# A change to a kernel

A Trainium2 kernel in raw Bass. Each change is traced through the code before it is run; then its result is given, and at the end why.

## The inputs

From the reference program:

~~~python
D_MODEL = 1024
BATCH = 1
SEQ = 512
DEPTH = 2
GRID_W = 64
CTX_LEN = 256
N_MIXERS = 3
N_MOD = 9
EPS = 1e-6
ROPE_BASE = 10000.0
D_FF = 128 * ((8 * D_MODEL + 3 * 128 - 1) // (3 * 128))
MLA_HEADS = D_MODEL // 128
MLA_NOPE = 128
MLA_ROPE = 64
MLA_V = 128
MLA_Q_RANK = 3 * D_MODEL // 8
MLA_KV_RANK = D_MODEL // 4
Q_BLOCK = 128
RET_HEADS = D_MODEL // 256
RET_DK = 256
RET_DV = 512
RET_CHUNK = 128
S5_GROUP = 16
S5_GROUPS = D_MODEL // S5_GROUP
S5_STATE = 64
S5_CHUNK = 128
DT_MIN = 1e-3
DT_MAX = 1e-1
N_MLA = (DEPTH + N_MIXERS - 1) // N_MIXERS
N_RET = (DEPTH + N_MIXERS - 2) // N_MIXERS
N_S5 = (DEPTH + N_MIXERS - 3) // N_MIXERS
kernel_name = 'hybrid_mla_retention_s5_dit'
~~~

The reference program's inputs, by name, type and shape:

~~~text
x: float32 [1, 512, 1024]
c: float32 [1, 1024]
ctx: float32 [1, 256, 1024]
c_ctx: float32 [1024]
ada_w: float32 [2, 1024, 9216]
ada_b: float32 [2, 9216]
norm_g: float32 [2, 3, 1024]
ffn_w_in: float32 [2, 2, 1024, 5632]
ffn_w_out: float32 [2, 2, 2816, 1024]
mla_w_in: float32 [1, 1024, 704]
mla_q_norm: float32 [1, 384]
mla_kv_norm: float32 [1, 256]
mla_w_uq: float32 [1, 384, 1536]
mla_w_ukv: float32 [1, 256, 2048]
mla_q_gain: float32 [1, 192]
mla_k_gain: float32 [1, 192]
mla_w_o: float32 [1, 1024, 1024]
ret_w_in: float32 [1, 1024, 6144]
ret_log1m_gamma: float32 [1, 2, 4]
ret_gn_gain: float32 [1, 2048]
ret_w_o: float32 [1, 2048, 1024]
s5_lam_re: float32 [0, 2, 64, 64]
s5_lam_im: float32 [0, 2, 64, 64]
s5_log_dt: float32 [0, 2, 64]
s5_b_re: float32 [0, 2, 64, 64, 16]
s5_b_im: float32 [0, 2, 64, 64, 16]
s5_c_re: float32 [0, 2, 64, 16, 64]
s5_c_im: float32 [0, 2, 64, 16, 64]
s5_d: float32 [0, 1024]
s5_glu_w: float32 [0, 1024, 2048]
s5_glu_b: float32 [0, 2048]
~~~

## The kernel

This version passes the check below. Parts that the changes do not touch are left out, as marked.

~~~python
from contextlib import ExitStack, contextmanager
import numpy as np
import concourse.bass as bass
from concourse import mybir
F32 = mybir.dt.float32
F32R = mybir.dt.float32r
ACT = mybir.ActivationFunctionType
ALU = mybir.AluOpType
AX_X = mybir.AxisListType.X
P = 128
D = 1024
KD = D // P
S, L = 512, 256
T = S + L
D_FF = P * ((8 * D + 3 * P - 1) // (3 * P))
BLOCKS = D_FF // (2 * P)
UNIT = 2048
N_MOD = 9
EPS = 1e-6
HEADS, NOPE, ROPE, DV = 8, 128, 64, 128
# ... lines 21 to 23 left out
FFN_UNITS = 3 * BLOCKS
MLA_PRE_UNITS, MLA_PAIR_UNITS, RET_UNITS = 3, 4, 8
N_UNITS = 4 * FFN_UNITS + MLA_PRE_UNITS + MLA_PAIR_UNITS * PAIRS + RET_UNITS * RET_HEADS
# ... lines 27 to 37 stand in the diff
A_BANKS = (1, 4, 6)
B_BANKS = (2, 5, 3, 5)
W_BANKS = (0, 3, 2, 5)
FIRST_CTX = ((2, 0, 5, L), (6, 0, 7, L))
# ... lines 42 to 53 stand in the diff
        self.n, self.i, self.per = {}, None, {}
    def ahead(self, sem, n):
        k = self.n.get(sem.name, 0) + n
        if self.i is None or not self.per.get(sem.name):
            return k
        return self.i * self.per[sem.name] + k
    def next(self, sem, n=1):
        v = self.ahead(sem, n)
        self.n[sem.name] = self.n.get(sem.name, 0) + n
        return v
    @contextmanager
    def loop(self, eng, times, per):
        before = dict(self.n)
        self.per = {s.name: v for s, v in per.items()}
        with eng.Fori(0, times) as i:
            self.i = i
            yield i
        took = {k: v - before.get(k, 0) for k, v in self.n.items() if v != before.get(k, 0)}
        assert took == self.per, f"an iteration takes {took}"
# ... lines 73 to 79 stand in the diff
        def sem(name):
            return ctx.enter_context(nc.semaphore(name))
        ps = ctx.enter_context(nc.psum_tensor("ps", [P, 8, 512], F32))
        h = sb("h", [P, KD, T])
        xnh = sb("xnh", [P, KD, T], F32R)
        xnl = sb("xnl", [P, KD, T], F32R)
        raw = sb("raw", [P, 2, UNIT])
        wh = sb("wh", [P, 2, UNIT], F32R)
        wl = sb("wl", [P, 2, UNIT], F32R)
# ... lines 89 to 95 stand in the diff
        lg = sb("lg", [P, 5, 8])
        row = sb("row", [P, 3, 2])
        eps = sb("eps", [P, 1])
        table = sb("table", [P, 1])
        def v(name):
# ... lines 101 to 115 stand in the diff
        ckvn = sb("ckvn", [P, 2, 2, T], F32R, mla_mem)
        krr = sb("krr", [P, 2, T], F32R, mla_mem)
# ... lines 118 to 143 left out
        loaded, x_loaded = sem("loaded"), sem("x_loaded")
        raw_full = [sem(f"raw_full{s}") for s in range(2)]
        w_hi = [sem(f"w_hi{s}") for s in range(2)]
# ... lines 147 to 152 stand in the diff
        sq_done, sq_added, ms_full, std_done = sem("sq_done"), sem("sq_added"), sem("ms_full"), sem("std_done")
        rms_ready, rms_full = sem("rms_ready"), sem("rms_full")
        prod_done, xn_hi, xn_ready = sem("prod_done"), sem("xn_hi"), sem("xn_ready")
        glu_full, silu_done, hid_done = sem("glu_full"), sem("silu_done"), sem("hid_done")
        hid_hi, hid_ready = sem("hid_hi"), sem("hid_ready")
        y_full, y_added = sem("y_full"), sem("y_added")
        item_full, item_sq, item_ms, item_std = sem("item_full"), sem("item_sq"), sem("item_ms"), sem("item_std")
        item_inv, item_rms = sem("item_inv"), sem("item_rms")
        item_v, item_swapped, item_rot = sem("item_v"), sem("item_swapped"), sem("item_rot")
        item_hi, item_ready = sem("item_hi"), sem("item_ready")
        v_full, v_hi, v_ready = sem("v_full"), sem("v_hi"), sem("v_ready")
        s_full, max_done, exp_done, p_done = sem("s_full"), sem("max_done"), sem("exp_done"), sem("p_done")
        pt_full, pt_hi, pt_ready = sem("pt_full"), sem("pt_hi"), sem("pt_ready")
# ... lines 166 to 170 left out
        sc_full, sc_val, sc_hi, sc_ready = sem("sc_full"), sem("sc_val"), sem("sc_hi"), sem("sc_ready")
        osum_ready, mu_full, cen_done = sem("osum_ready"), sem("mu_full"), sem("cen_done")
        vsq_done, vsq_added, var_full, rstd_done = sem("vsq_done"), sem("vsq_added"), sem("var_full"), sem("rstd_done")
        g_full, g_silu, g_val, g_hi, g_ready = sem("g_full"), sem("g_silu"), sem("g_val"), sem("g_hi"), sem("g_ready")
        stored = sem("stored")
        def two_tiles(bank):
            return ps[:, bank, :].rearrange("p (t e) -> p t e", t=2)
        def mod_col(layer, which):
            a = (layer * N_MOD + which) * KD
            return mods[:, a:a + KD, :]
        block = ctx.enter_context(nc.Block())
        @block.sync
        def _(sp):
# ... lines 184 to 192 stand in the diff
                    sp.dma_start(raw[:, s, :], weights[bass.ds(i * 2 + (2 + s), 1)].rearrange("u p e -> (u p) e")
                                 ).then_inc(raw_full[s], 16)
            if N_UNITS % 2:
                sp.wait_ge(w_ready[0], c.next(w_ready[0]))
                sp.dma_start(raw[:, 0, :], weights[N_UNITS - 1]).then_inc(raw_full[0], 16)
            c.next(y_added, 1 + 3 * KD * (BLOCKS + 1) + 2 * KD * PAIRS + KD * (2 * RET_HEADS + 1) + KD * (BLOCKS - 1))
            for m in range(KD):
                sp.wait_ge(y_added, c.next(y_added))
                sp.dma_start(out[m], h[:, m, 0:S]).then_inc(stored, 16)
            sp.wait_ge(stored, 16 * KD)
# ... lines 203 to 219 stand in the diff
            c.next(xn_ready, 2 * KD)
# ... lines 221 to 230 stand in the diff
        @block.tensor
        def _(pe):
            c = Count()
            mm = nc.tensor.matmul
            def three(dst, lhs, rhs, first, last, rows=slice(0, P)):
                mm(dst, lhs[1][rows], rhs[0][rows], start=first, stop=False)
                mm(dst, lhs[0][rows], rhs[1][rows], start=False, stop=False)
                return mm(dst, lhs[0][rows], rhs[0][rows], start=False, stop=last)
            def w(s, a, n=P):
                return wh[:, s, a:a + n], wl[:, s, a:a + n]
            def xn(k, a, n):
                return xnh[:, k, a:a + n], xnl[:, k, a:a + n]
# ... lines 243 to 248 left out
            def spread(banks, inv, n_tok, halves=1):
                n, m = n_tok // 4, P // halves
                for i in range(halves):
                    for g in range(4):
                        col = 2 * g + i
# ... lines 254 to 260 left out
            def norm_sums(i, parts=STREAMS):
                t0, n = parts[i]
                pe.wait_ge(sq_added, c.next(sq_added, SUMS))
                quarter_sums(7, L + P * i, ssum[:, t0:t0 + n], n, True, False)
                pe.wait_ge(sq_done, c.next(sq_done, KD))
                quarter_sums(7, L + P * i, act_buf[:, 0, t0:t0 + n], n, False, True).then_inc(ms_full, 1)
            def norm_spread(i, parts=STREAMS):
                n = parts[i][1] // 4
                pe.wait_ge(rms_ready, c.next(rms_ready))
                for g in range(4):
                    ins = mm(ps[:, 6 + i, g * n:g * n + n], quarter[:, 2 * g:2 * g + 1].to_broadcast([P, P]),
                             rms[:, P * i:P * i + n], start=True, stop=True)
                ins.then_inc(rms_full, 1)
            def last_y(y, parts=STREAMS):
                for m in range(KD):
                    if m == 2:
                        pe.wait_ge(y_added, c.ahead(y_added, 0))
                    if m >= 3:
                        pe.wait_ge(y_added, c.next(y_added))
                    y(m, parts[0], A_BANKS[m % 3], 0).then_inc(y_full, 1)
                for m in range(KD):
                    if m == 6:
                        pe.wait_ge(y_added, c.ahead(y_added, 3 + 4))
                    y(m, parts[1], B_BANKS[m // 2], L * (m % 2)).then_inc(y_full, 1)
                    if m == 1:
                        norm_sums(0, parts)
# ... lines 287 to 293 stand in the diff
                    for k in range(KD):
                        if fresh:
                            pe.wait_ge(xn_ready, c.next(xn_ready))
                        ins = three(ps[:, bank, col:col + n], w(s, k * 256 + half * P), xn(k, t0, n), k == 0, k == KD - 1)
                    return ins
                def up(j, s, y_left=None):
                    pe.wait_ge(w_ready[s], c.next(w_ready[s]))
                    pe.wait_ge(hid_done, c.next(hid_done))
                    groups = [(1, 3 * j + 1, 0, STREAMS[0]), (0, 3 * j, 0, STREAMS[0])] + \
                        [(0, 3 * j + 2, 0, STREAMS[1]), (1, 3 * j + 2, L, STREAMS[1])] * (n_streams - 1)
                    for g, (half, bank, col, part) in enumerate(groups):
                        if g == 1 and y_left is not None:
# ... lines 306 to 311 stand in the diff
                    for k in range(KD):
                        pe.wait_ge(xn_ready, c.next(xn_ready))
                        for half, bank in ((1, 1), (0, 0)):
                            three(ps[:, bank, 0:n], w(s0, k * 256 + half * P), xn(k, t0, n), k == 0, k == KD - 1)
                    pe.wait_ge(w_ready[s1], c.next(w_ready[s1]))
                    chain(1, s1, 4, 0, parts[0])
# ... lines 318 to 333 stand in the diff
                    for m in range(KD):
                        if m in (1, 2):
                            pe.wait_ge(hid_done, c.ahead(hid_done, m))
                        if m >= 3:
                            pe.wait_ge(y_added, c.next(y_added))
                        for i, (t0, n) in enumerate(streams):
                            for kk in range(2):
                                ins = three(ps[:, Y_SETS[m % 3][i], 0:n], w(s, kk * D + m * P),
# ... lines 342 to 348 stand in the diff
                    up(1, s1)
                    down(0, s0)
                    up(0, s1, y_left=3)
# ... lines 352 to 354 left out
                pe.wait_ge(w_ready[s0], c.next(w_ready[s0]))
# ... lines 356 to 365 left out
                else:
                    for m in range(KD):
                        if m < 2:
                            pe.wait_ge(y_added, c.ahead(y_added, m - 1))
                        if m >= 3:
                            pe.wait_ge(y_added, c.next(y_added))
# ... lines 372 to 381 stand in the diff
                    for k in range(ks):
                        ins = three(ps[:, sets[n_item % 3][i], 0:n], lhs(k), rhs(k, t0, n), k == 0, k == ks - 1)
                ins.then_inc(item_full, 1)
            def item_sum(bank, at=L, first=True, last=True, mat=ones):
                pe.wait_ge(item_sq, c.next(item_sq))
                quarter_sums(bank, at, sqb, T, first, last, mat).then_inc(item_ms, 1)
# ... lines 388 to 429 left out
            slot = s1
# ... lines 431 to 660 left out
        def _(act):
            c = Count()
            fn = nc.scalar.activation
            def split_hi(s, n=UNIT):
                act.wait_ge(raw_full[s], c.next(raw_full[s], 16))
                fn(wh[:, s, 0:n], raw[:, s, 0:n], ACT.Copy).then_inc(w_hi[s], 1)
            def c_silu():
                act.wait_ge(c_full, c.next(c_full, 16))
                fn(c_act[:], c_act[:], ACT.Silu).then_inc(c_ready, 1)
# ... lines 670 to 677 left out
            def sqrt_table():
                fn(table[:], eps[:], ACT.Sqrt)
# ... lines 680 to 685 left out
            def norm_hi(i, m, layer, k, parts=STREAMS):
                t0, n = parts[i]
                act.wait_ge(prod_done, c.next(prod_done))
                fn(xnh[:, m, t0:t0 + n], act_buf[:, m % 2, t0:t0 + n], ACT.Identity,
                   bias=mod_col(layer, 3 * k)[:, m, (t0 == S):(t0 == S) + 1]).then_inc(xn_hi, 1)
# ... lines 691 to 717 left out
            def ffn(n_streams, slot, after=None, load_c=False, last=False):
                n_tok = (S, T)[n_streams - 1]
                def up(j, par, s, first=False, refill=True):
                    act.wait_ge(glu_full, c.next(glu_full))
                    a, a_at = FIRST_CTX[j][0:2] if first else (3 * j + 2, 0)
# ... lines 723 to 734 left out
                def down(s, refill=True):
                    act.wait_ge(y_full, c.next(y_full, KD))
                    if refill:
                        split_hi(s)
# ... lines 739 to 744 left out
                def body(refill=True):
                    up(0, 1, s0)
                    up(1, 1, s1)
                    down(s0)
                    up(0, 0, s1)
                    up(1, 0, s0, refill=refill)
                    down(s1, refill=refill)
                per = {glu_full: 4, hid_ready: 4, hid_done: 4, y_full: 16, raw_full[0]: 48, raw_full[1]: 48}
# ... lines 753 to 762 left out
                act.wait_ge(hid_ready, c.next(hid_ready, 2))
                c.next(y_added, KD * (BLOCKS - 1))
# ... lines 765 to 792 stand in the diff
                act.wait_ge(item_full, c.next(item_full))
                if n_ready:
# ... lines 795 to 800 left out
                fn(sqb[:, S:T], ps[:, sets[n_item % 3][1], 0:L], ACT.Square).then_inc(item_sq, 1)
# ... lines 802 to 832 left out
            slot = s1
            tiles = [(hh, q) for hh in range(2) for q in (4, 5, 0, 1, 2, 3)]
            def exponent(n, hh, q):
# ... lines 836 to 839 left out
                fn(nrm[:, e, cols[0]:cols[1]], flat[:, cols[0]:cols[1]], ACT.Exp, bias=row[:, 0, b:b + 1],
                   accum_out=row[:, 1, b:b + 1]).then_inc(exp_done, 1)
# ... lines 842 to 964 left out
        def _(dve):
            c = Count()
            tt, ts, stt = nc.vector.tensor_tensor, nc.vector.tensor_scalar, nc.vector.scalar_tensor_tensor
            def split_lo(s, n=UNIT):
                dve.wait_ge(w_hi[s], c.next(w_hi[s]))
                tt(wl[:, s, 0:n], raw[:, s, 0:n], wh[:, s, 0:n].bitcast(F32), ALU.subtract).then_inc(w_ready[s], 1)
            def step(ins):
                ins.then_inc(dve_step, 1)
                dve.wait_ge(dve_step, c.next(dve_step))
            def ada_unit(s, half):
                dve.wait_ge(ada_full[s], c.next(ada_full[s], 16))
                for t in range(2):
                    w = adaw[:, s, t * D:t * D + D]
                    for j, prod in enumerate((ada_prod[:, t, :], w)):
                        ins = nc.vector.tensor_tensor_reduce(
                            out=prod, in0=w, in1=c_act[:, j, :], scale=1.0, scalar=0.0, op0=ALU.mult, op1=ALU.add,
# ... lines 981 to 995 stand in the diff
                g0 = _cols["norm_g"][0] + (layer * 3 + k) * 2 * KD
                gain = vec[:, g0:g0 + 2 * KD].rearrange("p (k j) -> p k j", j=2)
                step(stt(out=coef[:, 0, :, :], in0=mod_col(layer, 3 * k + 1), scalar=1.0, in1=gain,
                         op0=ALU.add, op1=ALU.mult))
            def add_square(m, part):
                t0, n = part
                dve.wait_ge(sq_done, c.next(sq_done, 2 if m == 1 else 1))
                if m > 1:
                    dve.wait_ge(sq_added, c.next(sq_added))
                tt(ssum[:, t0:t0 + n], ssum[:, t0:t0 + n], act_buf[:, (m - 1) % 2, t0:t0 + n], ALU.add).then_inc(sq_added, 1)
                if m == SUMS:
                    c.next(sq_added)
                    c.next(sq_done)
# ... lines 1009 to 1012 left out
            def normed(i, layer, k, parts=STREAMS, early=None):
# ... lines 1014 to 1016 left out
                shift = mod_col(layer, 3 * k)
# ... lines 1018 to 1044 left out
            def last_y(layer, k, s, parts=STREAMS, early=None):
# ... lines 1046 to 1057 left out
                split_lo(s)
                for m in (4, 6) if early is not None else (6,):
                    add_pair(m, parts[1], banks)
                for m in range(1, KD - 1):
                    add_square(m, parts[1])
                inverse_rms(1, parts)
                gate_coefs(layer, k)
                normed(1, layer, k, parts)
            def add_y(m, n_streams, n_y=None):
                n_y = m if n_y is None else n_y
                dve.wait_ge(y_full, c.next(y_full))
                for i, (t0, n) in enumerate(STREAMS[:n_streams]):
                    bank = Y_SETS[n_y % 3][i]
# ... lines 1071 to 1077 stand in the diff
                        split_lo(s)
                    b, b_at = FIRST_CTX[j][2:4] if first else (3 * j + 2, L)
                    dve.wait_ge(silu_done, c.next(silu_done))
                    ins = tt(act_buf[:, j, 0:S], act_buf[:, j, 0:S], ps[:, 3 * j + 1, :], ALU.mult)
                    if n_streams == 2:
                        ins = tt(act_buf[:, j, S:T], act_buf[:, j, S:T], ps[:, b, b_at:b_at + L], ALU.mult)
                    ins.then_inc(hid_done, 1)
                    dve.wait_ge(hid_hi, c.next(hid_hi))
                    tt(hidl[:, par, j, 0:n_tok], act_buf[:, j, 0:n_tok], hidh[:, par, j, 0:n_tok].bitcast(F32),
# ... lines 1087 to 1126 stand in the diff
                    down(s0, s1)
                    up(0, 0, s1)
                    up(1, 0)
                    down(None, s0)
                if last:
                    down(None)
# ... lines 1133 to 1138 stand in the diff
            step(ts(vec[:, a:b], vec[:, a:b], (NOPE + ROPE) ** -0.5, None, ALU.mult))
            dve.wait_ge(lg_step, c.next(lg_step))
            ts(lg[:, 1, :], lg[:, 0, :], -1.0, 1.0, ALU.mult, ALU.add).then_inc(lg_step, 1)
            dve.wait_ge(lg_step, c.next(lg_step, 2))
            step(ts(lg[:, 3, :], lg[:, 1, :], 1.0, None, ALU.is_equal))
            stt(out=lg[:, 4, :], in0=lg[:, 1, :], scalar=-1.0, in1=lg[:, 3, :], op0=ALU.add, op1=ALU.add)
            step(tt(lg[:, 2, :], lg[:, 2, :], lg[:, 3, :], ALU.add))
            step(nc.vector.reciprocal(lg[:, 4, :], lg[:, 4, :]))
# ... lines 1147 to 1170 stand in the diff
            def inverse():
                dve.wait_ge(item_std, c.next(item_std))
# ... lines 1173 to 1208 left out
            slot = s1
# ... lines 1210 to 1286 left out
            with c.loop(dve, PAIRS - 1, {item_std: 5, item_hi: 5, item_swapped: 1, v_hi: 3, s_full: 12, exp_done: 12,
                                         pt_hi: 12, o_hi: 4, y_full: 16, w_hi[0]: 2, w_hi[1]: 2, item_rms: 5,
# ... lines 1289 to 1296 stand in the diff
            gn0 = _cols["gn"][0]
            def head(i, last=False):
                def at(n):
# ... lines 1300 to 1305 left out
                ts(rt_flat[:, 0:640], dist[:, 256:DIST_W], -float(S), nlgb, ALU.add, ALU.mult).then_inc(dec_done, 1)
# ... lines 1307 to 1342 left out
                for jc in range(7):
                    if jc < 6:
# ... lines 1345 to 1347 left out
                        table = dec_flat[:, 384 - P * jc:384 - P * jc + S] if jc < 4 else \
# ... lines 1349 to 1405 left out
def _chunks(w, n_out):
    i, o = w.shape
    return w.reshape(i // P, P, o // n_out, n_out).transpose(2, 1, 0, 3).reshape(o // n_out, P, -1)
# ... lines 1409 to 1415 left out
def _ffn_units(w_in, w_out):
    a, b = _chunks(w_in[:, :D_FF], P), _chunks(w_in[:, D_FF:], P)
    up = np.concatenate([a.reshape(-1, P, KD, P), b.reshape(-1, P, KD, P)], 3).reshape(-1, P, UNIT)
    down = _rows(w_out, 2)
# ... lines 1420 to 1435 left out
def _ret_units(w_in, w_o):
    hdk, hdv = RET_HEADS * RET_DK, RET_HEADS * RET_DV
    u = _chunks(w_in, 256)
    q, k, val, gate = u[:4], u[4:8], u[8:16], u[16:24]
# ... lines 1440 to 1447 left out
def _tables():
    mats = np.zeros((P, N_MATS), np.float32)
    mats[:, 2 * P:2 * P + 32] = 1.0
    mats[:64, 2 * P + 32:2 * P + 48] = mats[64:, 2 * P + 48:2 * P + 64] = 1.0
# ... lines 1452 to 1459 stand in the diff
    sign = np.where((np.arange(64) & 16) == 0, -1.0, 1.0).astype(np.float32)[:, None]
    rope = np.stack([np.cos(ang), np.sin(ang) * sign], 1)
    rope = np.concatenate([rope, rope], 0).astype(np.float32)
# ... lines 1463 to 1466 left out
def kernel(**inputs):
# ... lines 1468 to 1475 left out
    units += _ret_units(a["ret_w_in"][0], a["ret_w_o"][0])
    units += _ffn_units(fi[1, 1], fo[1, 1])
# ... lines 1478 to 1484 stand in the diff
        return np.repeat(col(x), 2, axis=1)
# ... lines 1486 to 1498 stand in the diff
    args = [nc.dram_tensor(k, t.shape, F32, kind="ExternalInput").ap() for k, t in arrays.items()]
    out = nc.dram_tensor("out", (KD, P, S), F32, kind="ExternalOutput").ap()
# ... lines 1501 to 1503 left out
~~~

## The check

Each version is built for the chip and then run in the instruction-level simulator with its race detector on. The run must end, and the outputs must be finite and agree with the reference within bounds. A version can fail by a data race, a semaphore race, a deadlock, NaN or inf, wrong values, a read of memory that it has not written, or a refusal by the build. The simulator fills memory that was never written with NaN and refuses most reads of bytes that still belong to an earlier tile. The race detector takes semaphore waits and drains, with what follows from them, as order. Queue order serves between TensorE's matmuls and transposes, except in the row-tile case below; on another engine it does not order a compute instruction's write after an earlier compute instruction's read, whatever the distance. It also counts as data races, when nothing orders them, two engines on one PSUM bank and 32-partition quadrant, reads included; two matmuls from different row tiles of one tiling mode into one bank and quadrant; and two Pool instructions in which different Q7 cores both read or both write the same 16 partitions, the cores being counted from each operand's start partition. A wait on an engine's compute instruction covers its earlier compute instructions. Most reads of SBUF or PSUM bytes last written under another tensor's name are refused, padding included.

## Change 1, to the kernel above

~~~diff
--- before.py
+++ after.py
@@ -27,11 +27,10 @@
 ADA_UNITS = 2 * N_MOD * D // 256
 ADA_PER = 2
 ADA_0 = 2 * D // 256
-ADA_GATE = D // 256
-ADA_LOOP = ADA_PER * (BLOCKS // 2)
-ADA_1 = ADA_0 + 2 * ADA_GATE + 2 * ADA_LOOP
-ADA_2 = ADA_1 + ADA_PER + 2 * ADA_LOOP
-assert ADA_2 + 2 * ADA_PER + ADA_LOOP == ADA_UNITS
+ADA_BODY = 2 * ADA_PER
+ADA_1 = ADA_0 + (1 + BLOCKS // 2) * ADA_BODY
+ADA_2 = ADA_1 + (1 + BLOCKS // 2) * ADA_BODY
+assert ADA_2 + (BLOCKS // 2 - 1) * ADA_BODY == ADA_UNITS
 Y_SETS = ((6, 7), (0, 2), (3, 5))
 STREAMS = ((0, S), (S, L))
 HALVES = ((0, L), (L, L))
@@ -42,12 +41,12 @@
 SUMS = KD - 2
 _cols = {}
 _at = 0
-for _name, _n in (("ada_b", 2 * N_MOD * KD), ("norm_g", 6 * KD * 2), ("q_norm", 3), ("kv_norm", 2),
+for _name, _n in (("c", KD * 2), ("ada_b", 2 * N_MOD * KD), ("norm_g", 6 * KD * 2), ("q_norm", 3), ("kv_norm", 2),
                   ("qg_nope", 1), ("qg_rope", 1), ("kg_nope", 1), ("kg_rope", 1), ("gn", 16), ("log1m", 8)):
     _cols[_name] = (_at, _at + _n)
     _at += _n
 N_VEC = _at
-N_MATS = 2 * P + 72
+N_MATS = 2 * P + 74
 DIST_W = 896
 class Count:
     def __init__(self):
@@ -73,7 +72,7 @@
         for k, v in took.items():
             self.n[k] = before.get(k, 0) + v * times
         self.i, self.per = None, {}
-def build(nc, weights, ada, c_rows, vecs, consts, x_in, rope_mla, rope_ret, dist_in, out):
+def build(nc, weights, ada0, ada, c_rows, vecs, consts, x_in, rope_mla, rope_ret, dist_in, out):
     with ExitStack() as ctx:
         def sb(name, shape, dt=F32, where=ctx):
             return where.enter_context(nc.sbuf_tensor(name, shape, dt))
@@ -89,7 +88,8 @@
         mats = sb("mats", [P, N_MATS])
         swap, ident = mats[:, 0:P], mats[:, P:2 * P]
         ones, ones64 = mats[:, 2 * P:2 * P + 32], mats[:, 2 * P + 32:2 * P + 64]
-        quarter = mats[:, 2 * P + 64:N_MATS]
+        pick = mats[:, 2 * P + 64:2 * P + 66]
+        quarter = mats[:, 2 * P + 66:N_MATS]
         vec = sb("vec", [P, N_VEC])
         mods = sb("mods", [P, 2 * N_MOD * KD, 2])
         coef = sb("coef", [P, 2, KD, 2])
@@ -101,15 +101,22 @@
             a, b = _cols[name]
             return vec[:, a:b]
         ffn_mem = ExitStack()
-        hidh = sb("hidh", [P, 2, 2, T], F32R, ffn_mem)
-        hidl = sb("hidl", [P, 2, 2, T], F32R, ffn_mem)
         act_buf = sb("act_buf", [P, 2, T], F32, ffn_mem)
         ssum = sb("ssum", [P, T], F32, ffn_mem)
         rms = sb("rms", [P, T // 4], F32, ffn_mem)
+        start_mem = ExitStack()
+        c_col = sb("c_col", [P, KD, 32], F32, start_mem)
+        ada_rows = sb("ada_rows", [P, 2, 256], F32, start_mem)
+        start_mem.close()
+        c_act = sb("c_act", [P, 2, D], F32, ffn_mem)
+        start_mem = ExitStack()
+        ada_w = sb("ada_w", [P, ADA_0, UNIT], F32, start_mem)
+        start_mem.close()
+        hidh = sb("hidh", [P, 2, 2, T], F32R, ffn_mem)
+        hidl = sb("hidl", [P, 2, 2, T], F32R, ffn_mem)
         adaw = sb("adaw", [P, 2, UNIT], F32, ffn_mem)
-        c_act = sb("c_act", [P, 2, D], F32, ffn_mem)
         ada_prod = sb("ada_prod", [P, 2, D], F32, ffn_mem)
-        ada_sum = sb("ada_sum", [P, 2 * ADA_PER, 2], F32, ffn_mem)
+        ada_sum = sb("ada_sum", [P, 3 * ADA_PER, 2], F32, ffn_mem)
         ffn_mem.close()
         mla_mem = ExitStack()
         cqn = sb("cqn", [P, 2, 3, T], F32R, mla_mem)
@@ -147,6 +154,9 @@
         w_ready = [sem(f"w_ready{s}") for s in range(2)]
         ada_full = [sem(f"ada_full{s}") for s in range(2)]
         ada_used, ada_evac = sem("ada_used"), sem("ada_evac")
+        ada0_full, ada0_sum, ada0_row = sem("ada0_full"), sem("ada0_sum"), sem("ada0_row")
+        ada0_psum, ada0_evac = sem("ada0_psum"), sem("ada0_evac")
+        c_set, ctx_loaded = sem("c_set"), sem("ctx_loaded")
         c_full, c_ready = sem("c_full"), sem("c_ready")
         tab_full = sem("tab_full")
         dve_step = sem("dve_step")
@@ -184,9 +194,12 @@
             c = Count()
             sp.dma_start(vec[:], vecs).then_inc(loaded, 16)
             sp.dma_start(mats[:], consts).then_inc(loaded, 16)
-            sp.dma_start(h[:], x_in).then_inc(x_loaded, 16)
-            for s in range(2):
-                sp.dma_start(raw[:, s, :], weights[s]).then_inc(raw_full[s], 16)
+            sp.dma_start(h[:, :, 0:S], x_in[:, :, 0:S]).then_inc(x_loaded, 16)
+            for u in range(ADA_0):
+                sp.dma_start(ada_w[:, u, :], ada0[u]).then_inc(ada0_full, 16)
+                if u in (1, 3):
+                    sp.dma_start(raw[:, u // 2, :], weights[u // 2]).then_inc(raw_full[u // 2], 16)
+            sp.dma_start(h[:, :, S:T], x_in[:, :, S:T]).then_inc(ctx_loaded, 16)
             with c.loop(sp, (N_UNITS - 2) // 2, {w_ready[0]: 1, w_ready[1]: 1}) as i:
                 for s in range(2):
                     sp.wait_ge(w_ready[s], c.next(w_ready[s]))
@@ -203,17 +216,19 @@
         @block.gpsimd
         def _(pool):
             c = Count()
-            pool.dma_start(c_act[:].rearrange("p j d -> p (j d)"), c_rows).then_inc(c_full, 16)
-            for s in range(2):
-                pool.dma_start(adaw[:, s, :], ada[s]).then_inc(ada_full[s], 16)
             def ada_loop(first, times):
                 with c.loop(pool, times, {ada_used: 2}) as i:
-                    for j in range(2):
-                        s = (first + j) % 2
+                    for s in range(2):
                         pool.wait_ge(ada_used, c.next(ada_used))
-                        pool.dma_start(adaw[:, s, :], ada[bass.ds(i * 2 + (first + j), 1)].rearrange("u p e -> (u p) e")
+                        pool.dma_start(adaw[:, s, :], ada[bass.ds(i * 2 + (first + s), 1)].rearrange("u p e -> (u p) e")
                                        ).then_inc(ada_full[s], 16)
-            mid = ADA_1
+            def ada_start(first):
+                pool.dma_start(c_act[:].rearrange("p j d -> p (j d)"), c_rows).then_inc(c_full, 16)
+                for s in range(2):
+                    pool.dma_start(adaw[:, s, :], ada[first + s]).then_inc(ada_full[s], 16)
+            pool.wait_ge(ada0_psum, ADA_0 // 2)
+            ada_start(0)
+            mid = ADA_1 - ADA_0
             assert mid % 2 == 0 and ADA_UNITS % 2 == 0
             ada_loop(2, (mid - 2) // 2)
             c.next(ada_used, 2)
@@ -221,10 +236,8 @@
             pool.wait_ge(xn_ready, c.next(xn_ready, 2 * KD))
             pool.dma_start(cs[:], rope_mla).then_inc(tab_full, 16)
             pool.wait_ge(xn_ready, c.next(xn_ready, 2 * KD))
-            pool.dma_start(c_act[:].rearrange("p j d -> p (j d)"), c_rows).then_inc(c_full, 16)
-            for s in range(2):
-                pool.dma_start(adaw[:, s, :], ada[mid + s]).then_inc(ada_full[s], 16)
-            ada_loop(mid + 2, (ADA_UNITS - mid - 2) // 2)
+            ada_start(mid)
+            ada_loop(mid + 2, (ADA_UNITS - ADA_0 - mid - 2) // 2)
             pool.wait_ge(xn_ready, c.next(xn_ready, 4 * KD))
             pool.dma_start(cr[:], rope_ret).then_inc(tab_full, 16)
             pool.dma_start(dist[:], dist_in).then_inc(tab_full, 16)
@@ -287,7 +300,7 @@
                     if m == 4:
                         norm_spread(0, parts)
                 c.next(y_added, KD + 3)
-            def ffn(n_streams, slot, parts=STREAMS):
+            def ffn(n_streams, slot, parts=STREAMS, start=False):
                 streams = STREAMS[:n_streams]
                 def chain(half, s, bank, col, part, fresh=False):
                     t0, n = part
@@ -306,6 +319,62 @@
                             pe.wait_ge(y_added, c.next(y_added, y_left))
                         ins = chain(half, s, bank, col, part)
                     ins.then_inc(glu_full, 1)
+                def first_ctx(s0, s1):
+                    t0, n = parts[1]
+                    for j, s in enumerate((s0, s1)):
+                        a, a_at, b, b_at = FIRST_CTX[j] if n_streams == 2 else (3 * j, L, 3 * j + 1, L)
+                        for k in range(KD):
+                            if j == 0:
+                                pe.wait_ge(xn_ready, c.next(xn_ready))
+                            for half, bank, col in ((1, b, b_at), (0, a, a_at)):
+                                ins = three(ps[:, bank, col:col + n], w(s, k * 256 + half * P), xn(k, t0, n),
+                                            k == 0, k == KD - 1)
+                        ins.then_inc(glu_full, 1)
+                def start_ups():
+                    def ada_sums(g):
+                        for u in range(2):
+                            pe.wait_ge(ada0_full, 16 * (2 * g + u + 1))
+                            for k in range(KD):
+                                j = 32 * (k % 4)
+                                ins = mm(ps[j:j + 32, 2, 256 * u:256 * u + 256], c_col[:, k, :],
+                                         ada_w[:, 2 * g + u, k * 256:k * 256 + 256], start=(k < 4), stop=(k >= 4))
+                        ins.then_inc(ada0_sum, 1)
+                    def ada_turn(g):
+                        pe.wait_ge(ada0_row, g + 1)
+                        if g:
+                            pe.wait_ge(ada0_evac, g)
+                        for u in range(2):
+                            for j in range(2):
+                                at = 4 * u + 2 * j
+                                ins = mm(ps[:, 5, at:at + 2], ada_rows[:, u, j * P:j * P + P], pick, start=True, stop=True)
+                        ins.then_inc(ada0_psum, 1)
+                    def steps(j, ks):
+                        if 0 in ks:
+                            pe.wait_ge(w_ready[j], c.next(w_ready[j]))
+                        for k in ks:
+                            if j == 0:
+                                pe.wait_ge(xn_ready, c.next(xn_ready))
+                            for half, bank in ((1, 3 * j + 1), (0, 3 * j)):
+                                three(ps[:, bank, 0:S], w(j, k * 256 + half * P), xn(k, 0, S), k == 0, k == KD - 1)
+                    ada_sums(0)
+                    norm_sums(0)
+                    ada_turn(0)
+                    norm_spread(0)
+                    steps(0, (0, 1))
+                    ada_sums(1)
+                    ada_turn(1)
+                    steps(0, (2, 3))
+                    ada_sums(2)
+                    ada_turn(2)
+                    steps(1, (0, 1, 2, 3))
+                    ada_sums(3)
+                    ada_turn(3)
+                    for k in (4, 6):
+                        for j in range(2):
+                            steps(j, (k, k + 1))
+                    norm_sums(1)
+                    norm_spread(1)
+                    first_ctx(0, 1)
                 def first_ups(s0, s1):
                     pe.wait_ge(w_ready[s0], c.next(w_ready[s0]))
                     t0, n = parts[0]
@@ -318,16 +387,7 @@
                     norm_sums(1, parts)
                     chain(0, s1, 3, 0, parts[0])
                     norm_spread(1, parts)
-                    t0, n = parts[1]
-                    for j, s in enumerate((s0, s1)):
-                        a, a_at, b, b_at = FIRST_CTX[j] if n_streams == 2 else (3 * j, L, 3 * j + 1, L)
-                        for k in range(KD):
-                            if j == 0:
-                                pe.wait_ge(xn_ready, c.next(xn_ready))
-                            for half, bank, col in ((1, b, b_at), (0, a, a_at)):
-                                ins = three(ps[:, bank, col:col + n], w(s, k * 256 + half * P), xn(k, t0, n),
-                                            k == 0, k == KD - 1)
-                        ins.then_inc(glu_full, 1)
+                    first_ctx(s0, s1)
                 def down(par, s):
                     pe.wait_ge(w_ready[s], c.next(w_ready[s]))
                     pe.wait_ge(hid_ready, c.next(hid_ready, 2))
@@ -342,7 +402,10 @@
                                             (hidh[:, par, kk, t0:t0 + n], hidl[:, par, kk, t0:t0 + n]), kk == 0, kk == 1)
                         ins.then_inc(y_full, 1)
                 s0, s1 = slot, 1 - slot
-                first_ups(s0, s1)
+                if start:
+                    start_ups()
+                else:
+                    first_ups(s0, s1)
                 per = {w_ready[0]: 3, w_ready[1]: 3, hid_done: 4, y_added: 16, hid_ready: 4}
                 with c.loop(pe, BLOCKS // 2, per):
                     up(0, s0, y_left=0)
@@ -372,10 +435,9 @@
                         y(m, STREAMS[0], Y_SETS[m % 3][0], 0).then_inc(y_full, 1)
                 return 1 - slot
             pe.wait_ge(loaded, 32)
+            pe.wait_ge(c_set, 2)
             c.next(y_added)
-            norm_sums(0)
-            norm_spread(0)
-            slot = ffn(2, 0)
+            slot = ffn(2, 0, start=True)
             sets = ((0, 1), (2, 3), (4, 5))
             def project(n_item, lhs, rhs, ks):
                 for i, (t0, n) in enumerate(STREAMS):
@@ -765,28 +827,37 @@
                 last_y(*after, s0)
                 return 1 - slot
             act.wait_ge(loaded, 32)
+            act.wait_ge(c_set, 1)
             act.wait_ge(dve_step, c.next(dve_step))
-            c_silu()
+            fn(c_col[:, :, 0:2], v("c").rearrange("p (k j) -> p k j", j=2), ACT.Silu).then_inc(c_set, 1)
             fn(lg[:, 0, :], v("log1m"), ACT.Exp).then_inc(lg_step, 1)
             act.wait_ge(lg_step, c.next(lg_step, 2))
             fn(lg[:, 2, :], lg[:, 1, :], ACT.Ln).then_inc(lg_step, 1)
             c.next(lg_step)
+            def ada_copy(g):
+                act.wait_ge(ada0_sum, g + 1)
+                fn(ada_rows[:].rearrange("p u e -> p (u e)"), ps[:, 2, :], ACT.Copy).then_inc(ada0_row, 1)
+            sqrt_table()
             act.wait_ge(x_loaded, 16)
             c.next(y_added)
             for m in range(KD):
                 square(m, STREAMS[0], False)
-            sqrt_table()
-            split_hi(0)
-            split_hi(1)
+            ada_copy(0)
             norm_root(0)
-            for m in range(KD):
-                norm_hi(0, m, 0, 0)
+            for g in range(KD // 2):
+                if g:
+                    ada_copy(g)
+                for m in (2 * g, 2 * g + 1):
+                    norm_hi(0, m, 0, 0)
+                if g < 2:
+                    split_hi(g)
+            act.wait_ge(ctx_loaded, 16)
             for m in range(KD):
                 square(m, STREAMS[1], False)
             norm_root(1)
             for m in range(KD):
                 norm_hi(1, m, 0, 0)
-            slot = ffn(2, 0, (0, 1))
+            slot = ffn(2, 0, (0, 1), load_c=True)
             s0, s1 = slot, 1 - slot
             sets = ((0, 1), (2, 3), (4, 5))
             def item_square(n_item, row, n_ready=0):
@@ -981,15 +1052,28 @@
                             accum_out=ada_sum[:, 2 * half + t, j:j + 1])
                 ins.then_inc(ada_used, 1)
                 dve.wait_ge(ada_used, c.next(ada_used))
-            def ada_pair(chunk):
-                for s in range(ADA_PER):
-                    ada_unit(s, s)
+            def ada_out(half, unit, n):
                 b0 = _cols["ada_b"][0]
-                n = 2 * ADA_PER
-                at = slice(chunk, chunk + n) if isinstance(chunk, int) else bass.ds(chunk, n)
+                at = slice(2 * unit, 2 * unit + n) if isinstance(unit, int) else bass.ds(2 * unit, n)
                 bias = vec[:, b0:b0 + 2 * N_MOD * KD].rearrange("p (k j) -> p k j", j=1)[:, at, :]
-                tt(mods[:, at, :], ada_sum[:], bias.to_broadcast([P, n, 2]), ALU.add).then_inc(ada_evac, 1)
+                tt(mods[:, at, :], ada_sum[:, 2 * half:2 * half + n, :], bias.to_broadcast([P, n, 2]), ALU.add
+                   ).then_inc(ada_evac, 1)
                 dve.wait_ge(ada_evac, c.next(ada_evac))
+            def ada_pair(unit, s):
+                for j in range(2):
+                    ada_unit((s + j) % 2, j)
+                ada_out(0, unit, 4)
+            def ada_quarter(s, q):
+                if q == 0:
+                    dve.wait_ge(ada_full[s], c.next(ada_full[s], 16))
+                t, j = q // 2, q % 2
+                w = adaw[:, s, t * D:t * D + D]
+                ins = nc.vector.tensor_tensor_reduce(
+                    out=(ada_prod[:, t, :], w)[j], in0=w, in1=c_act[:, j, :], scale=1.0, scalar=0.0, op0=ALU.mult, op1=ALU.add,
+                    accum_out=ada_sum[:, 4 + t, j:j + 1])
+                if q == 3:
+                    ins.then_inc(ada_used, 1)
+                    dve.wait_ge(ada_used, c.next(ada_used))
             def gate_coefs(layer, k):
                 step(ts(coef[:, 1, :, :], mod_col(layer, 3 * k + 2), 0.5 if k != 1 else 1.0, None, ALU.mult))
             def coefs(layer, k):
@@ -1071,7 +1155,7 @@
                     ins = stt(out=h[:, m, t0:t0 + n], in0=ps[:, bank, 0:n], scalar=coef[:, 1, m, i:i + 1],
                               in1=h[:, m, t0:t0 + n], op0=ALU.mult, op1=ALU.add)
                 ins.then_inc(y_added, 1)
-            def ffn(n_streams, slot, after=None, ada_halves=0, ada_first=0, ada_before=(0, 0), gate=False, new_c=False, last=False):
+            def ffn(n_streams, slot, after=None, ada_first=None, ada_early=False, last=False):
                 n_tok = (S, T)[n_streams - 1]
                 def up(j, par, s=None, first=False):
                     if first:
@@ -1087,40 +1171,52 @@
                        ALU.subtract).then_inc(hid_ready, 1)
                     if s is not None and not first:
                         split_lo(s)
-                def down(s, s_mid=None):
+                def down(s, s_mid=None, unit=None):
                     for m in range(KD):
                         add_y(m, n_streams)
                         if m == 3 and s_mid is not None:
                             split_lo(s_mid)
+                        if unit is not None and m % 2:
+                            ada_quarter(unit % 2, m // 2)
                     if s is not None:
                         split_lo(s)
+                    if unit is not None:
+                        ada_out(2, unit, 2)
                 s0, s1 = slot, 1 - slot
                 at = ada_first
-                for j, n_units in enumerate(ada_before):
+                for j in range(2):
                     up(j, 0, (s0, s1)[j], first=True)
-                    for g in range(0, n_units, ADA_PER):
-                        if new_c and at == ada_first:
+                    if ada_early:
+                        if j == 0:
                             dve.wait_ge(c_ready, c.next(c_ready))
-                        ada_pair(2 * at)
+                        ada_pair(at, at % 2)
                         at += ADA_PER
-                    if gate and j == 0:
-                        gate_coefs(0, 0)
+                if ada_first == ADA_0:
+                    gate_coefs(0, 0)
+                def body(first=None, pairs=None, extra=None):
+                    up(0, 1, s0)
+                    if pairs is not None:
+                        ada_pair(pairs, 0)
+                    up(1, 1)
+                    down(s0, s1, unit=extra)
+                    up(0, 0, s1)
+                    if pairs is not None:
+                        ada_pair(pairs + ADA_PER, 0)
+                    elif extra is not None:
+                        ada_pair(extra + 1, (extra + 1) % 2)
+                    up(1, 0)
+                    down(s1, s0, unit=None if extra is None else extra + 3)
                 per = {silu_done: 4, hid_hi: 4, w_hi[0]: 3, w_hi[1]: 3, y_full: 16}
-                if ada_halves:
-                    per.update({ada_full[0]: 16 * ada_halves, ada_full[1]: 16 * ada_halves, ada_used: ADA_PER * ada_halves,
-                                ada_evac: ada_halves})
-                stride = 2 * ADA_PER * ada_halves
-                with c.loop(dve, BLOCKS // 2 - (1 if last else 0), per) as i:
-                    up(0, 1, s0)
-                    if ada_halves:
-                        ada_pair(i * stride + 2 * at)
-                    up(1, 1)
-                    down(s0, s1)
-                    up(0, 0, s1)
-                    if ada_halves == 2:
-                        ada_pair(i * stride + 2 * (at + ADA_PER))
-                    up(1, 0)
-                    down(s1, s0)
+                if ada_first is None:
+                    with c.loop(dve, BLOCKS // 2 - (1 if last else 0), per):
+                        body()
+                else:
+                    body(extra=at if ada_early else None)
+                    at += ADA_BODY if ada_early else 0
+                    per.update({ada_full[0]: 32, ada_full[1]: 32, ada_used: 4, ada_evac: 2})
+                    assert at % 2 == 0
+                    with c.loop(dve, BLOCKS // 2 - 1, per) as i:
+                        body(pairs=i * ADA_BODY + at)
                 if last:
                     up(0, 1, s0)
                     up(1, 1)
@@ -1133,6 +1229,8 @@
                 else:
                     last_y(*after, s0)
                 return 1 - slot
+            nc.vector.memset(table[:], 0.0).then_inc(y_added, 1)
+            nc.vector.memset(c_col[:], 0.0).then_inc(c_set, 1)
             step(nc.vector.memset(eps[:], EPS))
             dve.wait_ge(loaded, 32)
             a, b = _cols["qg_nope"][0], _cols["qg_rope"][1]
@@ -1147,24 +1245,41 @@
             step(tt(lg[:, 2, :], lg[:, 2, :], lg[:, 4, :], ALU.mult))
             step(tt(lg[:, 2, :], lg[:, 2, :], lg[:, 0, :], ALU.mult))
             step(ts(lg[:, 1, :], lg[:, 2, :], -1.0, None, ALU.mult))
-            assert ADA_0 == KD
-            dve.wait_ge(c_ready, c.next(c_ready))
-            nc.vector.memset(table[:], 0.0).then_inc(y_added, 1)
-            for g in range(0, ADA_0, ADA_PER):
-                ada_pair(2 * g)
-                for m in range(g + 1, g + 3):
-                    if m <= SUMS:
-                        add_square(m, STREAMS[0])
-            split_lo(0)
-            split_lo(1)
-            coefs(0, 0)
+            def ada_first(g):
+                b0, g0 = _cols["ada_b"][0], _cols["norm_g"][0]
+                dve.wait_ge(ada0_psum, g + 1)
+                to = mods[:, 0:2 * KD, :].rearrange("p (w k) j -> p w k j", w=2)[:, :, 2 * g:2 * g + 2, :]
+                bias = vec[:, b0:b0 + 2 * KD].rearrange("p (w k j) -> p w k j", w=2, j=1)[:, :, 2 * g:2 * g + 2, :]
+                tt(to, ps[:, 5, 0:8].rearrange("p (w k j) -> p w k j", w=2, k=2), bias.to_broadcast([P, 2, 2, 2]), ALU.add
+                   ).then_inc(ada0_evac, 1)
+                dve.wait_ge(ada0_evac, g + 1)
+                gain = vec[:, g0 + 4 * g:g0 + 4 * g + 4].rearrange("p (k j) -> p k j", j=2)
+                step(stt(out=coef[:, 0, 2 * g:2 * g + 2, :], in0=mods[:, KD + 2 * g:KD + 2 * g + 2, :], scalar=1.0, in1=gain,
+                         op0=ALU.add, op1=ALU.mult))
+            for m in range(1, SUMS + 1):
+                add_square(m, STREAMS[0])
             inverse_rms(0)
-            normed(0, 0, 0)
+            dve.wait_ge(rms_full, c.next(rms_full))
+            shift = mod_col(0, 0)
+            for g in range(KD // 2):
+                ada_first(g)
+                if g:
+                    dve.wait_ge(xn_ready, c.next(xn_ready, 2))
+                for m in (2 * g, 2 * g + 1):
+                    stt(out=act_buf[:, m % 2, 0:S], in0=h[:, m, 0:S], scalar=coef[:, 0, m, 0:1], in1=ps[:, 6, :],
+                        op0=ALU.mult, op1=ALU.mult).then_inc(prod_done, 1)
+                for m in (2 * g, 2 * g + 1):
+                    dve.wait_ge(xn_hi, c.next(xn_hi))
+                    stt(out=xnl[:, m, 0:S], in0=act_buf[:, m % 2, 0:S], scalar=shift[:, m, 0:1],
+                        in1=xnh[:, m, 0:S].bitcast(F32), op0=ALU.add, op1=ALU.subtract).then_inc(xn_ready, 1)
+                if g < 2:
+                    split_lo(g)
+            c.next(xn_ready, 2)
             for m in range(1, SUMS + 1):
                 add_square(m, STREAMS[1])
             inverse_rms(1)
             normed(1, 0, 0)
-            slot = ffn(2, 0, (0, 1), 2, ADA_0, (ADA_GATE, ADA_GATE), gate=True)
+            slot = ffn(2, 0, (0, 1), ADA_0, True)
             s0, s1 = slot, 1 - slot
             sets = ((0, 1), (2, 3), (4, 5))
             gate_cols = {n: v(n) for n in ("q_norm", "kv_norm", "qg_nope", "qg_rope", "kg_nope", "kg_rope")}
@@ -1289,8 +1404,8 @@
                                          dve_step: 1 + 12}):
                 pair()
             pair(last=True)
-            slot = ffn(2, slot, (1, 0), 2, ADA_1, (0, ADA_PER), new_c=True)
-            slot = ffn(2, slot, (1, 1), 1, ADA_2, (ADA_PER, ADA_PER))
+            slot = ffn(2, slot, (1, 0), ADA_1, True)
+            slot = ffn(2, slot, (1, 1), ADA_2)
             s0, s1 = slot, 1 - slot
             dve.wait_ge(tab_full, 48)
             c.next(o_full, 4 * PAIRS)
@@ -1452,8 +1567,10 @@
     for p in range(P):
         mats[p ^ 16, p] = 1.0
         mats[p, P + p] = 1.0
+        if p % 32 < 2:
+            mats[p, 2 * P + 64 + p % 32] = 1.0
         if p % 16 == 0:
-            mats[p, 2 * P + 64 + p // 16] = 1.0
+            mats[p, 2 * P + 66 + p // 16] = 1.0
     pos = np.arange(S)
     a_row, a_col = _angles(pos // 64, 32), _angles(pos % 64, 32)
     ang = np.concatenate([a_row, a_row, a_col, a_col], 1).T
@@ -1478,7 +1595,8 @@
     weights = np.stack(units)
     assert weights.shape == (N_UNITS, P, UNIT)
     ada = np.concatenate([a["ada_w"][i].T.reshape(-1, 2, P, D) for i in range(2)])
-    ada = ada.transpose(0, 2, 1, 3).reshape(ADA_UNITS, P, UNIT)
+    ada = ada.transpose(0, 2, 1, 3).reshape(ADA_UNITS, P, UNIT)[ADA_0:]
+    ada0 = _chunks(a["ada_w"][0][:, :2 * D], 256).reshape(2, ADA_0 // 2, P, UNIT).transpose(1, 0, 2, 3).reshape(ADA_0, P, UNIT)
     def col(x):
         return x.reshape(-1, P).T
     def twice(x):
@@ -1486,13 +1604,13 @@
     c_rows = np.broadcast_to(np.stack([a["c"][0], a["c_ctx"]]).reshape(1, 2 * D), (P, 2 * D))
     qg, kg = a["mla_q_gain"][0], a["mla_k_gain"][0]
     vecs = np.concatenate([
-        col(a["ada_b"]), twice(a["norm_g"]), col(a["mla_q_norm"][0]), col(a["mla_kv_norm"][0]),
+        np.stack([col(a["c"][0]), col(a["c_ctx"])], 2).reshape(P, -1), col(a["ada_b"]), twice(a["norm_g"]), col(a["mla_q_norm"][0]), col(a["mla_kv_norm"][0]),
         col(qg[:NOPE]), col(np.concatenate([qg[NOPE:]] * 2)), col(kg[:NOPE]), col(np.concatenate([kg[NOPE:]] * 2)),
         col(a["ret_gn_gain"][0]), np.broadcast_to(a["ret_log1m_gamma"][0].reshape(1, 8), (P, 8))], 1)
     assert vecs.shape == (P, N_VEC)
     x = np.concatenate([a["x"][0], a["ctx"][0]], 0).T.reshape(KD, P, T).transpose(1, 0, 2)
     mats, rope, ret, dist = _tables()
-    arrays = {"weights": weights, "ada": ada, "c_rows": c_rows, "vecs": vecs, "consts": mats, "x_in": x, "rope_mla": rope,
+    arrays = {"weights": weights, "ada0": ada0, "ada": ada, "c_rows": c_rows, "vecs": vecs, "consts": mats, "x_in": x, "rope_mla": rope,
               "rope_ret": ret, "dist_in": dist}
     arrays = {k: np.ascontiguousarray(t) for k, t in arrays.items()}
     nc = _bacc.Bacc("TRN2", target_bir_lowering=False, num_devices=1)
~~~

### Trace

1. Hunks in order.
- Constants: `ADA_BODY`, new `ADA_1` and `ADA_2`. `vec` gains the `c` columns, `mats` grows by 2 (`pick`).
- Memory: `c_col` and `ada_rows` lie over `c_act`; `ada_w` lies over `hidh`, `hidl`, `adaw`, `ada_prod`, `ada_sum`. `ada_sum` grows.
- Semaphores: `ada0_full`, `ada0_sum`, `ada0_row`, `ada0_psum`, `ada0_evac`, `c_set`, `ctx_loaded`.
- Sync: split `h` load, eight `ada_w` loads on `ada0_full`. Pool: `ada_start`, gated by `ada0_psum`.
- Tensor: `start_ups` (banks 2, 5, 7, 6, 0, 1, 3, 4), `first_ctx`. Scalar: Silu into `c_col`, `ada_copy`. Vector: `ada_out`, `ada_quarter`, `body`, `ada_first`.
- Host: `ada0`, `pick`, `c` columns.

2. Do the constants agree? D_FF = 128·22 = 2816, so BLOCKS = 11 and BLOCKS//2 = 5. ADA_UNITS = 72, ADA_0 = 8, ADA_1 = 8+6·4 = 32, ADA_2 = 56, and 56+4·4 = 72. First ffn: units 8..11 in the early pairs, 12 (extra), 13 and 14 (pair), 15 (extra+3), then four trips of 4 reach 31. Second: 32..55. Third: 56..71. Pool with `mid` = 24 loads 2+11·2 = 24 and then 2+19·2 = 40, total 64 = 72−8. Slots: unit 12 slot 0, 13 slot 1, 14 slot 0, 15 slot 1, matching the alternating loads.

3. Does the overlay cause a stale or early write? `ada_w` takes 65536 bytes; its last read is `ada_sums(3)`. `c_col` is last read there too, and `ada_rows` in `ada_turn(3)`. Pool writes `c_act` and `adaw` after `pool.wait_ge(ada0_psum, ADA_0 // 2)` = 4, the increment on the last matmul of `ada_turn(3)`. `hidh` is written after `glu_full`, raised only in `first_ctx`; `hidl` follows `hid_hi`. `ada_prod` and `ada_sum` come after the first `up`. Every new owner is ordered after the old one. All 32 columns of `c_col` are memset and only 0:2 overwritten, after `act.wait_ge(c_set, 1)`.

4. `c_set`: can value 1 come from another increment? ACT's own increment follows its wait, so only the vector memset meets 1; PE waits for both, 2. `table` is memset earlier on the vector queue than `c_col`, so the ACT wait also orders `sqrt_table()`, and `eps` is covered by the `dve_step` wait.

5. Is accumulation in bank 2 right? For u=0, k=0..3 start in quadrants 0, 32, 64, 96, and k=4..7 add. For u=1 `start` clears bits over the whole bank and quadrant, u=0 columns included, but as the Trainium skill's PSUM page states only bits are cleared, and u=0 is finished. `ada_copy` reads all 128 written partitions. `pick[p, p%32]` = 1 then sums four quadrants into columns 4u+2j. `ada0` unit 2g+u is chunk 4u+g, so w=u and k=2g+j. `ada_first` reads `"p (w k j)"`, which matches, and the gain offset 4g is right.

6. PSUM conflicts between engines. ACT reads bank 2 after `ada0_sum` g+1; PE rewrites it only after `pe.wait_ge(ada0_row, g + 1)` in `ada_turn(g)`. Vector reads bank 5 after `ada0_psum` g+1; PE writes turn g after `ada0_evac` g. `first_ctx` touches banks 2 and 5: the last ACT read is covered by row 4, the last vector read by the `xn_ready` waits for k=6, 7. Bank 6 is read by vector for stream 0 and rewritten after those waits. `steps` uses 0, 1, 3, 4, with `start` at k=0 only.

7. Vector head loop. At g=0 `act_buf` was last read by PE's sums; `rms_full` follows. At g≥1 `dve.wait_ge(xn_ready, c.next(xn_ready, 2))` waits 2, 4, 6 and `xn_hi` covers ACT's reads; the final `c.next(xn_ready, 2)` brings 8. `norm_hi` reads `mods` after `prod_done`, which follows `ada_first(g)`. The body of `normed` is left out, so its counts cannot be compared.

8. Does a cycle exist? PE: sums 0, norm, turn 0, spread, steps on xn 0 and 1, sums 1. ACT: squares, copy 0, root, hi 0 and 1, `split_hi(0)`, copy 1. Vector: first(0), xn 0 and 1, `split_lo(0)`, first(1) needing turn 1. `w_ready[0]` needs only g=0 work; `w_ready[1]` needs g=1, and PE asks for it after turn 2, which needs copy 2, placed after `split_hi(1)`. Copy 2 needs sums 2, after xn 2 and 3. No cycle appears.

9. `h` halves: stream 0 is ordered by `x_loaded`, stream 1 by `ctx_loaded`, and vector reads follow `sq_done`. Each of those two semaphores has one DMA.

10. `ada0_full`: which increments can meet each wait? The sync engine issues `sp.dma_start(ada_w[:, u, :], ada0[u]).then_inc(ada0_full, 16)` for u = 0..7 with no wait between. PE runs `pe.wait_ge(ada0_full, 16 * (2 * g + u + 1))`: 16, 32, up to 128. At 16, all eight DMAs may be in flight. A 128-partition load runs on 16 engines, each posting its own +1. If 15 engines finish unit 0 and one of them also finishes unit 1, the value is 16 while unit 0 lacks an engine's share. The Trainium skill's DMA page describes this case: two DMAs in flight on one semaphore let a wait for 16·(k+1) pass before DMA k has landed, and completion is not FIFO per issuing engine.

11. Does another line close it? PE's earlier waits are `loaded` 32 and `c_set` 2, neither tied to `ada_w`. Sharing the SP queue does not order the loads' increments of `ada0_full`. Only the last wait, 128, is a full total. Contrast: `loaded` is waited at its total 32, `stored` at 16·KD, and `raw_full` and `ada_full` are per slot. So waits 16 through 112 can be met by different increments, and `ada_sums(0)` may read `ada_w[:, 0, :]` still being written.

12. Weighing: layout, PSUM order, counts and overlays close on printed lines. The standing fault is the shared `ada0_full` with partial waits, met first at PE's wait for 16. It is a semaphore race by the check's definition; the unordered read of `ada_w` is its consequence. The forecast is a report of a semaphore race, with some room for a checker that treats loads from one queue as completing in order.

Verdict before the run: it fails with a semaphore race (chance of passing: 30 in 100).

### Result

The version failed with a semaphore race.

~~~text
SemaphoreRace: PE (I-186) waits for semaphore $112 ada0_full >= 16, which can be met by SP (I-55) (incremented it to 16) and also by SP (I-64) (incremented it to 128): on hardware the wait may pass after either.
~~~

## Trying a fix

Step 10 found this fault: the PE (I-186) wait for `ada0_full >= 16` is met by SP (I-55) or, in the message, SP (I-64) at 128. Each pair that `ada_sums(g)` reads needs its own semaphore, waited at its total of 32.

~~~diff
--- before.py
+++ after.py
@@ -155,5 +155,6 @@
         ada_full = [sem(f"ada_full{s}") for s in range(2)]
         ada_used, ada_evac = sem("ada_used"), sem("ada_evac")
-        ada0_full, ada0_sum, ada0_row = sem("ada0_full"), sem("ada0_sum"), sem("ada0_row")
+        ada0_full = [sem(f"ada0_full{g}") for g in range(ADA_0 // 2)]
+        ada0_sum, ada0_row = sem("ada0_sum"), sem("ada0_row")
         ada0_psum, ada0_evac = sem("ada0_psum"), sem("ada0_evac")
         c_set, ctx_loaded = sem("c_set"), sem("ctx_loaded")
@@ -197,5 +198,5 @@
             sp.dma_start(h[:, :, 0:S], x_in[:, :, 0:S]).then_inc(x_loaded, 16)
             for u in range(ADA_0):
-                sp.dma_start(ada_w[:, u, :], ada0[u]).then_inc(ada0_full, 16)
+                sp.dma_start(ada_w[:, u, :], ada0[u]).then_inc(ada0_full[u // 2], 16)
                 if u in (1, 3):
                     sp.dma_start(raw[:, u // 2, :], weights[u // 2]).then_inc(raw_full[u // 2], 16)
@@ -333,6 +334,6 @@
                 def start_ups():
                     def ada_sums(g):
+                        pe.wait_ge(ada0_full[g], 32)
                         for u in range(2):
-                            pe.wait_ge(ada0_full, 16 * (2 * g + u + 1))
                             for k in range(KD):
                                 j = 32 * (k % 4)
~~~

Each of the four semaphores receives two increments of 16 and is waited only at 32, so every wait needs both loads that `ada_sums(g)` reads, as with `loaded`. Three more semaphores are allocated, within the 256 on the core, of which some are reserved, unless left-out lines use nearly all. No load gains a wait, so no cycle is added. The main risk is a second fault hidden behind this first wait, in the new head or the rearranged modulation units. Chance of passing: 82 in 100.

The patched version read memory that it had not written, or went out of bounds.

~~~text
RuntimeError: Attempt to read data for sbuf tensor mods (id: 14) accessed memory that's uninitialized
~~~

### A second try, on top of the first

The semaphore race is gone; a fault that it hid now shows. The message reports a read of unwritten `mods`. Unit u fills columns 2u and 2u+1. The change takes `ADA_1` from 8+8+20 = 36 to 32, so the first `ffn` ends at column 63, while `mod_col(0, 8)` is columns 64 to 71, units 32 to 35. These come in the second `ffn`'s early pairs, but `last_y` calls `gate_coefs(layer, k)` before it; its call for (0, 2) likely closes the attention part, in left-out lines. That gate has to be taken after the early pairs and before the first `add_y`. Skipping it in `last_y` for (0, 2) and taking it there keeps the new unit plan; the `ada_first == ADA_0` test gave only the first `ffn` this step. The other ranges, (0, 1) to (1, 2), are complete when needed.

~~~diff
--- before.py
+++ after.py
@@ -1147,5 +1147,6 @@
                     add_square(m, parts[1])
                 inverse_rms(1, parts)
-                gate_coefs(layer, k)
+                if (layer, k) != (0, 2):
+                    gate_coefs(layer, k)
                 normed(1, layer, k, parts)
             def add_y(m, n_streams, n_y=None):
@@ -1193,6 +1194,6 @@
                         ada_pair(at, at % 2)
                         at += ADA_PER
-                if ada_first == ADA_0:
-                    gate_coefs(0, 0)
+                if ada_early:
+                    gate_coefs(0, 0 if ada_first == ADA_0 else 2)
                 def body(first=None, pairs=None, extra=None):
                     up(0, 1, s0)
~~~

Both early pairs finish units 32 to 35 and wait on `ada_evac` before the gate reads columns 64 to 71, and `body` starts its adds afterwards. One `dve_step` moves from before the second `ffn` into it, outside every counted loop, so totals agree. The remaining risk is the left-out end of the attention part, should it take this gate by another route, and a further fault behind this one. Chance of passing: 83 in 100.

The patched version passed the check.

The run confirms both hunks together and bears out the guess at the left-out call for (0, 2); neither hunk was proven alone, and the patched version was not run on a chip. The patch cures both faults. It gives up one overlap: the matmuls on the even unit of a pair now wait for the odd unit's load as well. The printed lines show no other place to mend.

## Why change 1 failed

The rule for the first fault stands on the Trainium skill's DMA page: a load completes as up to 16 separate +1 writes, completion is not FIFO per issuing engine, and a later load's early engines can fill the count for an earlier one. So a partial total over loads in flight together proves nothing about any one of them. Before the change `ada_w` did not exist: these units went through `adaw`, with one semaphore per slot and each refill held back by `ada_used`.

A chip could be harmed too: the page reports stale partitions measured on trn2 with shared semaphores. Here the matmuls of `ada_sums` could read `ada_w` before it has landed.

The second fault is one of program order. A reader of `mods` must come after the `ada_out` that fills its columns, and no wait can mend a read that the same engine issues before the write. With `ADA_1` at 36 the first `ffn` had filled the gate columns before the attention part ended.

The trace in hindsight. The forecast was right about the first failure. Steps 10 and 11 decided it, and the result settles that the increments which loads issued on one queue, with no wait between, make to one semaphore are not ordered.

Step 3 is false in "raised only in `first_ctx`": `up` also raises `glu_full`, though `first_ctx` raises it first in this `ffn`.

Step 2's totals are right, but it compared how many units are computed and loaded, and never when their columns are first read. That is how the second fault passed it, and step 12's "close on printed lines" was too wide.

Step 7 left the counts of `normed` open, its lines being left out; the patched version's pass shows no fault in them.

To carry over. Where several loads raise one semaphore, and a later one is ordered neither after a wait nor after the loads which that wait counts, the wait must ask for their full total, or the loads that it counts need a semaphore of their own. Where a change moves the point at which a table's columns are computed, check each range against its first reader, not only the totals.
